# A change to a kernel

A Trainium2 kernel in Tile. Each change is traced through the code before it is run; then its result is given, and at the end why.

## The inputs

From the reference program:

~~~python
D_MODEL = 2048
BATCH = 1
SEQ = 512
DEPTH = 1
CTX_LEN = 256
GRID_W = 64
N_DIR = 2
D_MIX = D_MODEL
SSD_WIDTH = D_MIX // 2
GDN_WIDTH = D_MIX - SSD_WIDTH
SSD_HEAD_DIM = 64
SSD_HEADS = SSD_WIDTH // SSD_HEAD_DIM
SSD_GROUPS = 2
SSD_HEADS_PER_GROUP = SSD_HEADS // SSD_GROUPS
SSD_STATE = 128
SSD_CONV_DIM = SSD_WIDTH + 2 * SSD_GROUPS * SSD_STATE
GDN_HEAD_DIM = 128
GDN_HEADS = GDN_WIDTH // GDN_HEAD_DIM
GDN_CONV_DIM = 3 * GDN_WIDTH
CONV_K = 5
CHUNK = 128
EPS = 1e-6
OFF_XBC = D_MIX
OFF_DT = OFF_XBC + SSD_CONV_DIM
OFF_QKV = OFF_DT + N_DIR * SSD_HEADS
OFF_BETA = OFF_QKV + GDN_CONV_DIM
OFF_ALPHA = OFF_BETA + N_DIR * GDN_HEADS
IN_DIM = OFF_ALPHA + N_DIR * GDN_HEADS
DEPTH_2 = 2
N_MEM = 256
W_MEM = D_MODEL // 4
W_CONV = (D_MODEL - W_MEM) // 2
W_DIFF = D_MODEL - W_MEM - W_CONV
W_MIX = W_CONV + W_DIFF + W_MEM
CONV_GROUP_DIM = 128
CONV_GROUPS = W_CONV // CONV_GROUP_DIM
CONV_WIDTH = 3
DIFF_V_DIM = 128
DIFF_HALF_DIM = 64
MEM_HEAD_DIM = 128
def setup_inputs(seed=0):
    out = dict(first_inputs(seed))
    for name, value in second_inputs(seed + 1).items():
        if name != "x":
            out[name + "_2"] = value
    return out
def setup_inputs(seed=0):
    import zlib
    import numpy as np
    out = dict(_drawn_inputs(seed))
    spreads = {}
    factors = {'c_ctx': 3.634,
     'b_ada': 3.205,
     'conv_ssd_b': 5.177,
     'ssd_d': 3.224,
     'ssd_norm_w': 2.763,
     'gdn_norm_w': 4.775,
     'conv_b_2': 6.095,
     'diff_q_norm_g_2': 7.679,
     'diff_k_norm_g_2': 8.0,
     'lambda_k2_2': 5.373,
     'diff_head_norm_g_2': 7.5,
     'mem_norm_g_2': 8.0,
     'mem_q_norm_g_2': 8.0,
     'mem_k_norm_g_2': 8.0}
    for name, (base, spread) in spreads.items():
        noise = np.random.default_rng([zlib.crc32(name.encode()), seed]).standard_normal(out[name].shape)
        drawn = base * np.exp(spread * noise) if base else spread * noise
        out[name] = jnp.asarray(drawn.astype(out[name].dtype))
    for name, factor in factors.items():
        out[name] = (out[name] * factor).astype(out[name].dtype)
    return out
~~~

## The kernel

This version passes the check below. Parts that the changes do not touch are left out, as marked.

~~~python
import math
from contextlib import ExitStack, contextmanager
import numpy as np
import concourse.bass as bass
import concourse.tile as tile
# ... lines 6 to 11 stand in the diff
ADD, SUB, MUL, MAX, MIN, POW = ALU.add, ALU.subtract, ALU.mult, ALU.max, ALU.min, ALU.pow
P = 128
WPRIO = 400
D = 2048
KT = 16
EPS = 1e-6
# ... lines 18 to 21 left out
NCONST = ["ident", "LS", "US", "LI", "UI", "C32", "H32", "Y32", "C64", "H64", "Y64"]
def shape_constants():
# ... lines 24 to 26 left out
    for s in (32, 64):
# ... lines 28 to 30 left out
        m[f"H{s}"] = dia & np.where(bi % 2 == 0, i >= j, i <= j)
        m[f"Y{s}"] = (dia & np.where(bi % 2 == 1, i >= j, i <= j)).T
    cst = np.concatenate([m[n].astype(np.float32) for n in NCONST], axis=1)
    dist = np.abs(np.arange(P)[:, None] - (np.arange(896)[None, :] - 384)).astype(np.float32)
    e2 = np.zeros((P, 48), np.float32)
    e2[np.arange(48), np.arange(48)] = 1.0
    e2[64 + np.arange(48), np.arange(48)] = 1.0
    return np.concatenate([cst, dist, e2], axis=1)
NCST = len(NCONST) * P + 896 + 48
COLS = {}
_n = 0
for _name, _w in (
    ("pre", 16), ("post", 16), ("ssdn", 8), ("gdnn", 1), ("c", 16), ("cc", 16), ("bada", 48),
    ("csw", 60), ("csb", 12), ("cgw", 120), ("dsk", 8), ("ng", 32), ("mng", 32), ("cw2", 36), ("cb2", 12),
    ("dqg", 2), ("dkg", 2), ("dhg", 2), ("mqg", 2), ("mkg", 2),
):
    COLS[_name] = _n
    _n += _w
NCOLS = _n
def lay_out(inp):
    a = {k: np.asarray(v) for k, v in inp.items()}
    def tiles(v):
        return v.reshape(-1, P).T
    def fm(w):
        n = w.shape[1] // P
        return np.ascontiguousarray(w.reshape(2, 8, P, n, P).transpose(3, 0, 2, 1, 4)).reshape(n, 2, P, 1024)
    def tm(w, g):
        n = w.shape[1] // g
        return np.ascontiguousarray(w.reshape(8, 2, P, n, g).transpose(3, 0, 2, 1, 4)).reshape(n, 8, P, 2 * g)
    o = {}
    o["xT"] = np.ascontiguousarray(a["x"][0].T).reshape(KT, P, SEQ)
    o["cT"] = np.ascontiguousarray(a["ctx"][0].T.reshape(8, 2, P, CTX).transpose(0, 2, 1, 3)).reshape(8, P, 512)
    o["mT"] = np.ascontiguousarray(a["mem_2"][0].T.reshape(8, 2, P, 256).transpose(0, 2, 1, 3)).reshape(8, P, 512)
    cw2 = a["conv_w_2"].reshape(2 * 3 * 6, P).T
    dup = lambda v: np.concatenate([v, v], axis=1).T
    cols = [
        tiles(a["pre_norm_w"]), tiles(a["post_norm_w"]), tiles(a["ssd_norm_w"]), tiles(a["gdn_norm_w"]),
        tiles(a["c"]), tiles(a["c_ctx"]), tiles(a["b_ada"]), tiles(a["conv_ssd_w"]), tiles(a["conv_ssd_b"]),
        tiles(a["conv_gdn_w"]), tiles(np.repeat(a["ssd_d"][0], 64)), tiles(a["norm_g_2"]), tiles(a["mem_norm_g_2"]),
        cw2, tiles(a["conv_b_2"]), dup(a["diff_q_norm_g_2"]), dup(a["diff_k_norm_g_2"]),
        a["diff_head_norm_g_2"].T, a["mem_q_norm_g_2"].T, a["mem_k_norm_g_2"].T,
    ]
    o["cols"] = np.ascontiguousarray(np.concatenate(cols, axis=1))
    db, gb = a["ssd_dt_bias"][0], a["gdn_dt_bias"][0]
    da, ga = a["ssd_a_log"][0], a["gdn_a_log"][0]
    o["rowp"] = np.concatenate(
# ... lines 77 to 80 left out
    small = np.concatenate([w[:, 3584:3600], w[:, 6704:6712], w[:, 3600:3616], w[:, 6712:6720], w[:, 6688:6704]], axis=1)
    o["w_small"] = np.ascontiguousarray(small.reshape(2, 8, P, 64).transpose(0, 2, 1, 3)).reshape(2, P, 512)
    o["w_in"] = fm(np.concatenate([w[:, :3584], w[:, 3616:6688]], axis=1))
# ... lines 84 to 95 left out
class K:
    def __init__(self, tc, I, out):
        self.tc, self.nc, self.I, self.out = tc, tc.nc, I, out
# ... lines 99 to 105 left out
    def split(self, hi, lo, src, eng=None):
        nc = self.nc
        nc.scalar.copy(hi, src)
        (eng or nc.vector).tensor_tensor(out=lo, in0=src, in1=hi.bitcast(F32), op=SUB)
    def wpiece(self, src, n, pool=None):
        nc = self.nc
        with self.tc.high_priority(WPRIO):
            raw = self.wst.tile([P, 1024], F32, tag="wr", name="wr", bufs=3)
            hi = self.wst.tile([P, 1024], F32R, tag="wh", name="wh", bufs=2)
            lo = self.wst.tile([P, 1024], F32R, tag="wl", name="wl", bufs=2)
# ... lines 116 to 118 left out
    def proj_fm(self, outs, src, m=P):
        nc = self.nc
        for half in range(2):
            hi, lo = self.wpiece(src[half], 8 * m)
# ... lines 123 to 129 left out
    def proj_tm(self, pss, src, g, xh, xl):
        nc = self.nc
        for pc in range(8):
            hi, lo = self.wpiece(src[pc], 2 * g)
            for t, ps in enumerate(pss):
                ts = slice(t * P, (t + 1) * P)
                for k in range(2):
                    kk = 2 * pc + k
                    s = slice(k * g, (k + 1) * g)
                    nc.tensor.matmul(ps, lhsT=xh[kk][:, ts], rhs=hi[:, s], start=kk == 0, stop=False)
                    nc.tensor.matmul(ps, lhsT=xh[kk][:, ts], rhs=lo[:, s], start=False, stop=False)
                    nc.tensor.matmul(ps, lhsT=xl[kk][:, ts], rhs=hi[:, s], start=False, stop=kk == 15)
    def psum(self, tag, name=None):
        return self.pp.tile([P, 512], F32, tag=tag, name=name or tag)
    def big(self, name, dt=F32):
        return self.xy.tile([P, 512], dt, tag="xy", name=name)
    def tmp(self, name, dt=F32):
        return self.wk.tile([P, 512], dt, tag="t", name=name)
    def small(self, shape, name):
        return self.sm.tile(shape, F32, tag=f"s{int(np.prod(shape[1:]))}", name=name)
    def transposes(self, ps, src, n=4, idn=None):
# ... lines 151 to 159 stand in the diff
        nc, tc, I = self.nc, self.tc, self.I
# ... lines 161 to 167 stand in the diff
        nm = len(NCONST) * P
# ... lines 169 to 185 stand in the diff
        c0 = COLS["csw"]
        nc.vector.tensor_scalar(out=self.hcw, in0=self.cols[:, c0:c0 + 192], scalar1=0.5, scalar2=None, op0=MUL)
        self.negc = self.cp.tile([P, 48], F32, name="negc")
        nc.scalar.activation(out=self.negc, in_=self.rowp[:, 48:96], func=AF.Exp)
# ... lines 190 to 195 stand in the diff
        lm = self.wk.tile([P, 4, 64], F32, tag="t", name="lm")
        nc.vector.tensor_tensor(out=lm, in0=lamv[:, :, 0, :], in1=lamv[:, :, 1, :], op=MUL)
        ls = self.cp.tile([P, 4], F32, name="ls")
        nc.vector.tensor_reduce(out=ls, in_=lm, axis=AX.X, op=ADD)
        le = self.cp.tile([P, 4], F32, name="le")
        nc.scalar.activation(out=le, in_=ls, func=AF.Exp)
        self.nlam = self.cp.tile([P, 2], F32, name="nlam")
        self.lam_init = [0.8 - 0.6 * float(np.exp(-0.3 * l)) for l in range(2)]
        for l in range(2):
            nc.vector.scalar_tensor_tensor(
                out=self.nlam[:, l:l + 1], in0=le[:, 2 * l + 1:2 * l + 2], scalar=self.lam_init[l],
                in1=le[:, 2 * l:2 * l + 1], op0=SUB, op1=SUB)
    def rstd_cols(self, sq, n, width, out):
        nc, t = self.nc, n // P
# ... lines 210 to 218 stand in the diff
            cols = self.small([P, t], "rcols")
        self.rstd_cols(sq, n, width, cols)
        dg = self.tmp("rdiag")
        for c in range(t):
            nc.vector.tensor_scalar(out=dg[:, c * P:(c + 1) * P], in0=self.C["ident"], scalar1=cols[:, c:c + 1], scalar2=None, op0=MUL)
        ps = self.psum("g", "rs")
        nc.tensor.matmul(ps[:, :n], lhsT=self.ones, rhs=dg[:, :n], start=True, stop=True)
        nc.scalar.copy(out, ps[:, :n])
    def square_sum(self, tiles, name):
        nc = self.nc
        acc = None
        for i, t in enumerate(tiles):
            s = self.tmp("sq")
            nc.scalar.activation(out=s, in_=t, func=AF.Square)
            if acc is None:
                acc = self.wk.tile([P, 512], F32, tag="acc", name=name)
# ... lines 235 to 240 left out
    def ada_setup(self):
        nc = self.nc
        self.cc = cc = self.cp.tile([P, 32], F32, name="ccat")
        c0 = COLS["c"]
        th = self.cp.tile([P, 32], F32, name="cth")
        nc.vector.tensor_scalar(out=cc, in0=self.cols[:, c0:c0 + 32], scalar1=0.5, scalar2=None, op0=MUL)
        nc.scalar.activation(out=th, in_=cc, func=AF.Tanh)
        nc.vector.scalar_tensor_tensor(out=cc, in0=th, scalar=1.0, in1=cc, op0=ADD, op1=MUL)
        self.cs = self.cp.tile([P, KT, 4], F32R, name="cs")
# ... lines 250 to 252 left out
        self.mod = self.cp.tile([P, 32, 2], F32, name="mod")
        self.am = self.cp.tile([P, KT, 2], F32, name="am")
    def ada_chunk(self, cch):
# ... lines 256 to 266 stand in the diff
                nc.tensor.matmul(pss[h][:4], lhsT=self.cs[:, k, :], rhs=lo[:, s], start=False, stop=k == 15)
        tp = self.psum("ch", "adat")
        for h in range(2):
            rows = self.tmp("adar")
            nc.scalar.copy(rows[:4, :], pss[h][:4])
# ... lines 272 to 274 left out
        m = self.mod[:, cch * 8:(cch + 1) * 8, :]
        c0 = COLS["bada"] + cch * 8
# ... lines 277 to 279 left out
    def gate_cols(self, out):
        nc = self.nc
        acc = [self.wk.tile([P, 1024], F32, tag="gacc", name="gacc") for _ in range(2)]
        for k in range(KT):
            for h in range(2):
                w = self.wk.tile([P, 1024], F32, tag="gw", name="gw")
                nc.sync.dma_start(out=w, in_=self.I["w_ada"][4 + h, k])
                c = self.cc[:, k:k + 1]
                if k == 0:
                    nc.vector.tensor_scalar(out=acc[h], in0=w, scalar1=c, scalar2=None, op0=MUL)
                else:
                    nc.vector.scalar_tensor_tensor(out=acc[h], in0=w, scalar=c, in1=acc[h], op0=MUL, op1=ADD)
        ps = self.psum("g", "gate")
        for m in range(16):
            nc.tensor.matmul(ps[:, 2 * m:2 * m + 2], lhsT=acc[m // 8][:, (m % 8) * P:(m % 8 + 1) * P], rhs=self.ones[:, 0:2],
                             start=True, stop=True)
# ... lines 296 to 302 stand in the diff
            x = self.tmp("mT")
            nc.sync.dma_start(out=x, in_=self.I["mT"][t])
            h, lo = [self.wk.tile([P, 512], F32R, tag=n, name=n) for n in ("mh", "ml")]
            for j in range(2):
                s = slice(j * 256, (j + 1) * 256)
                g = self.col("mng", l * 16 + 2 * t + j)
                nc.scalar.activation(out=h[:, s], in_=x[:, s], func=AF.Copy, scale=g)
                nc.vector.scalar_tensor_tensor(out=lo[:, s], in0=x[:, s], scalar=g,
                                               in1=h[:, s].bitcast(F32), op0=MUL, op1=SUB)
                mh.append(h[:, s])
                ml.append(lo[:, s])
            if l == 0:
                if t == 0:
                    acc = self.wk.tile([P, 512], F32, tag="acc", name="macc")
                self.sq_add(acc, x, t == 0)
        if l == 0:
            a2 = self.tmp("macc2")
            nc.vector.tensor_tensor(out=a2[:, :256], in0=acc[:, :256], in1=acc[:, 256:], op=ADD)
# ... lines 321 to 326 stand in the diff
        self.proj_tm(pss, self.I[f"w_mkv{l}"][0], 512, mh, ml)
        kts = []
        for t in range(2):
            ss = self.small([P, 4], "mkss")
            for h in range(4):
                j = self.junk()
                nc.scalar.activation(out=j, in_=pss[t][:, h * P:(h + 1) * P], func=AF.Square,
# ... lines 334 to 340 stand in the diff
            kts.append(kt)
        gm = self.small([P, 1], "gm")
# ... lines 343 to 349 left out
        pss = [self.psum("mm", "mv") for _ in range(2)]
# ... lines 351 to 356 left out
    def junk(self):
        return self.wk.tile([P, P], F32, tag="junk", name="junk", bufs=2)
    def load_x(self):
        nc = self.nc
        self.cts, self.xts = [], []
        for t in range(8):
            m = self.wk.tile([P, 512], F32, tag="cT", name="cT")
# ... lines 364 to 370 stand in the diff
        a2 = self.tmp("cacc2")
        nc.vector.tensor_tensor(out=a2[:, :256], in0=acc[:, :256], in1=acc[:, 256:], op=ADD)
        self.rc = self.wk.tile([P, 256], F32, tag="rc", name="rc", bufs=1)
        self.rstd_bcast(a2, 256, D, self.rc)
        acc = self.square_sum(self.xts, "xacc")
        self.rx = self.wk.tile([P, 512], F32, tag="rx", name="rx")
        self.rstd_bcast(acc, 512, D, self.rx)
    def modulate(self, half):
# ... lines 379 to 381 left out
        c0 = COLS["pre"] + 8 * half
# ... lines 383 to 397 left out
    def _mod1(self, x, r, k, s, h, l):
        nc = self.nc
        sh = self.mod[:, k, s:s + 1]
# ... lines 401 to 405 left out
    def tables(self, ph, ps):
        nc, n = self.nc, ph.n
        sm = self.tmp("smt")
# ... lines 409 to 413 left out
        T = lambda name, w=48: self.tb.tile([P, w, n], F32, tag=f"tab{name}{ph.name}", name=name)
        W = lambda name, w=48: self.wk.tile([P, w, n], F32, tag="t", name=name)
        bias = self.rowp[:, 0:48].rearrange("p (c o) -> p c o", o=1).to_broadcast([P, 48, n])
# ... lines 417 to 424 left out
        nc.vector.reciprocal(out=s, in_=s)
# ... lines 426 to 468 left out
        cT = cum.rearrange("p c n -> p n c")
# ... lines 470 to 487 left out
        ps = self.psum("g", "rows")
# ... lines 489 to 505 left out
        x, acc = self.tmp("cx")[:, :tok], self.tmp("cacc")[:, :tok]
        nc.scalar.copy(x, ps)
        bias = self.hcb[:, bidx:bidx + 1] if bidx is not None else 0.0
        nc.scalar.activation(out=acc, in_=ps, func=AF.Identity, scale=w(2), bias=bias)
        L = 64 if ph.lat else 256
# ... lines 511 to 523 left out
        for ph, (ps, _, _), out in zip(phs, tg, outs):
            self.conv_silu(ps, ph, 72 + t, None, 24, out)
    def unit_tile(self, name):
        return self.wk.tile([P, 512], F32, tag=f"in{name}", name=name)
# ... lines 528 to 535 left out
    def seg(self, ph, ps, c, u, name, cols=None):
        t = self.tmp(name)
        cols = self.ucol(ph, ph.ncum, c, u, False) if cols is None else cols
# ... lines 539 to 542 left out
    def stage_a(self, ph, u, kT):
        nc = self.nc
        v4 = lambda t: t.rearrange("p (m j) -> p m j", m=4)
        tp = self.psum("g", "ktp")
        self.transposes(tp, kT)
        ss = self.small([P, 4], "kss")
# ... lines 549 to 587 left out
        nc.gpsimd.tensor_tensor(out=v4(b1), in0=self.m4("LS"), in1=self.ucol(ph, ph.be, 0, u), op=MUL)
        nc.gpsimd.tensor_tensor(out=v4(b2), in0=self.m4("US"), in1=self.ucol(ph, ph.be, 8, u), op=MUL)
# ... lines 590 to 593 left out
        nc.vector.transpose(out=At, in_=A)
        nc.sync.dma_start(out=R.At, in_=At)
# ... lines 596 to 604 stand in the diff
                    l0 = d * 64 + 16 * i + 4 * b
                    s = src[32 * b:32 * b + 32, :].rearrange("i (m j) -> m i j", m=4)[:, :, 32 * b:32 * b + 32]
                    nc.sync.dma_start(out=L[l0:l0 + 4], in_=s)
        Xf = X.rearrange("p a b -> p (a b)")
        nc.gpsimd.memset(Xf, 0.0)
        nc.gpsimd.memset(Xf[:, 0::33], 1.0)
        for j in range(31):
            r, c = 31 - j, j + 1
            t = T[:, :r * c].rearrange("p (r c) -> p r c", c=c)
# ... lines 614 to 622 left out
    def inverse(self, ph, u):
        nc = self.nc
        v4 = lambda t: t.rearrange("p (m j) -> p m j", m=4)
# ... lines 626 to 629 left out
        for d in range(2):
            x = self.wk.tile([P, 512], F32, tag=f"X{d}", name=f"X{d}")
            nc.gpsimd.memset(x, 0.0)
            for b in range(4):
                r0 = 64 * d + l0 + 4 * b
# ... lines 635 to 637 left out
        A = self.wk.tile([P, 512], F32, tag="ldA", name="ldA")
# ... lines 639 to 669 left out
    def stage_c(self, ph, u, vT, qT=None):
        nc = self.nc
        v4 = lambda t: t.rearrange("p (m j) -> p m j", m=4)
        R = ph.units[u]
        ms = [slice(m * P, (m + 1) * P) for m in range(4)]
        T = self.inverse(ph, u)
        kn = self.wk.tile([P, 512], F32, tag="ldkn", name="ldkn")
        nc.sync.dma_start(out=kn, in_=R.kn)
        ktm = self.wk.tile([P, 512], F32, tag="ldktm", name="ldktm")
# ... lines 679 to 690 left out
        if ph.lat:
# ... lines 692 to 696 left out
            cq = self.small([P, 4], "cq")
            self.rsqrt_small(cq, ssq, 1.0, 4)
            DT = self.wk.tile([P, 512], F32, tag="ldDT", name="ldDT")
# ... lines 700 to 717 left out
        for i in range(ph.n):
            for d in range(2):
                for hl, h in enumerate(heads):
                    ch = i if d == 0 else ph.n - 1 - i
                    m = ch if ph.lat else 2 * hl + ch
                    self.chunk(ph, d, h, ch, ms[m], i, T[d], kn, ke[d], vb[d], at, qd, o if ph.lat else None, done)
        if not ph.lat:
            return
        sso = self.small([P, 4], "sso")
# ... lines 727 to 737 stand in the diff
        oT = self.tmp("oT")
        nc.scalar.activation(out=oT, in_=op, func=AF.Copy, scale=self.col("gdnn"))
        nc.sync.dma_start(out=self.yd[8 + u], in_=oT)
    def chunk(self, ph, d, h, ch, m, i, T, kn, ke, vb, at, qd, o, done):
# ... lines 742 to 745 left out
        ps = self.psum("ch", f"ch")
# ... lines 747 to 775 left out
        for ph, (ps, _, _), out in zip(phs, tg, outs):
            self.conv_silu(ps, ph, t, t, 12, out)
    def ssd_states(self, g, btm, xtm, hp):
# ... lines 779 to 781 left out
        for ph in (self.pc, self.pl):
            n = ph.n
            for i in range(n - 1 if ph.lat else n):
                for d in range(2):
                    ch = i if d == 0 else n - 1 - i
                    c0 = 24 * d + 8 * g
# ... lines 788 to 792 left out
                    new = self.wk.tile([P, 512], F32, tag="hp", name="hp")
# ... lines 794 to 803 left out
    def ssd_group(self, g):
        nc, wk = self.nc, self.wk
        pl, both = self.pl, (self.pl, self.pc)
        v4 = lambda t: t.rearrange("p (m j) -> p m j", m=4)
# ... lines 808 to 815 left out
        cT = wk.tile([P, 512], F32, tag="cT", name="cT")
# ... lines 817 to 833 left out
        hp = [[None] * 4, [None] * 4]
        self.ssd_states(g, btm, xtm, hp)
        sqa = wk.tile([P, 512], F32, tag="sqa", name="sqa")
        for pr in range(4):
# ... lines 838 to 862 left out
            nc.vector.scalar_tensor_tensor(out=y, in0=xs, scalar=self.col("dsk", 4 * g + pr), in1=yd, op0=MUL, op1=ADD)
            for d in range(2):
# ... lines 865 to 870 left out
                c0 = 24 * d + 8 * g + 2 * pr
                sel = self.wk.tile([112, 2, 64], F32R, tag="sel", name="sel")
# ... lines 873 to 883 left out
        rb = self.tmp("rb")
# ... lines 885 to 892 left out
        ps = tg[0][0]
# ... lines 894 to 898 left out
    def work(self, name, bufs):
        @contextmanager
        def scope():
            with self.tc.tile_pool(name=name, bufs=1) as p:
                old, self.wk = getattr(self, "wk", None), Work(p, bufs)
                yield
                self.wk = old
        return scope()
    def block1(self):
# ... lines 908 to 912 left out
        with ExitStack() as st:
            pp = st.enter_context(tc.tile_pool(name="pp1", bufs=1, space=bass.MemoryType.PSUM))
            self.pp = Psum(pp, {"mm": 2, "mc": 1, "g": 3, "ch": 2})
            dram = lambda n, sh: self.dr.tile(sh, F32, name=n)
            self.zd, self.yd, self.rbd = dram("zd", [16, P, 512]), dram("yd", [16, P, 512]), dram("rbd", [2, P, 512])
            self.S = [[None] * GH for _ in range(2)]
            phs = []
            for name, lat, n in (("c", False, 2), ("l", True, 4)):
                ph = Ph()
                ph.name, ph.lat, ph.n, ph.tok, ph.uh, ph.ul = name, lat, n, n * P, [], []
                ph.units = [Unit() for _ in range(8 if lat else 4)]
                phs.append(ph)
            pc, pl = self.pc, self.pl = phs
# ... lines 926 to 932 stand in the diff
                for h in range(2):
# ... lines 934 to 936 left out
            self.tb = st.enter_context(tc.tile_pool(name="tb", bufs=1))
            self.zp = Work(st.enter_context(tc.tile_pool(name="zp", bufs=1)), {"zt": 2, "zu": 2})
            with self.work("wkT", {"t": 16}):
                tg = self.targets((pl, pc), "smallp")
                self.proj_fm([(t[0][:64], t[1], t[2]) for t in tg], self.I["w_small"], 64)
# ... lines 942 to 948 stand in the diff
                        self.stage_a(pl, 2 * p + j, ls[j])
                    self.stage_a(pc, p, c)
                    if p == 1:
# ... lines 952 to 962 stand in the diff
                self.z_tile(next(z))
            two = {n: 2 for n in ("inqT", "invT", "ldkn")}
            with self.work("wkC", {"t": 4, "junk": 2, "r": 3, "vn": 3, "S": 8, **two}):
# ... lines 966 to 991 left out
    def y1(self):
        nc = self.nc
        yh, yl = [], []
        rb = None
        for k in range(16):
            y = self.tmp("y1")
            nc.sync.dma_start(out=y, in_=self.yd[k])
            if k < 8:
                if k % 4 == 0:
                    rb = self.wk.tile([P, 512], F32, tag="acc", name="rbr")
# ... lines 1002 to 1008 left out
            self.split(h, l, y)
            yh.append(h)
            yl.append(l)
        return yh, yl
    def merge1(self):
        nc = self.nc
        with self.work("wkO", {"t": 5, "junk": 2, "mh": 8, "ml": 8, "acc": 2, "rO": 1, "gacc": 2, "gw": 2}):
            yh, yl = self.y1()
            gp = self.wk.tile([P, KT], F32, tag="gp", name="gp")
# ... lines 1018 to 1023 stand in the diff
                ps = self.psum("mm", "o1")
                self.proj_fm([(ps, yh, yl)], self.I["w_out"][m])
                o = self.big("O")
                nc.vector.tensor_copy(o, ps)
                self.sq_add(acc, o, m == 0)
                O.append(o)
            rO = self.wk.tile([P, 512], F32, tag="rO", name="rO")
            self.rstd_bcast(acc, 512, D, rO)
            xa = self.wk.tile([P, 512], F32, tag="acc", name="xacc")
            self.xd = [self.dr.tile([KT, P, 512], F32, name=f"xd{l}") for l in range(2)]
            self.xh, self.xl = [], []
            for k in range(16):
                xr = self.tmp("xr")
                nc.sync.dma_start(out=xr, in_=self.I["xT"][k])
                o = O[k]
                nc.vector.scalar_tensor_tensor(out=o, in0=o, scalar=gp[:, k:k + 1], in1=rO, op0=MUL, op1=MUL)
                nc.vector.tensor_tensor(out=o, in0=o, in1=xr, op=ADD)
# ... lines 1041 to 1048 stand in the diff
        g = self.col("ng", l * 16 + k)
        h, lo = self.big("xh", F32R), self.big("xl", F32R)
        nc.scalar.activation(out=h, in_=x, func=AF.Copy, scale=g)
        nc.vector.scalar_tensor_tensor(out=lo, in0=x, scalar=g, in1=h.bitcast(F32), op0=MUL, op1=SUB)
        self.xh.append(h)
        self.xl.append(lo)
        self.sq_add(acc, x, k == 0)
    def x_stats(self, acc):
        nc = self.nc
        self.rstd_bcast(acc, 512, D, self.rb2, self.rc2)
    def tm_group(self, src, g):
# ... lines 1060 to 1082 stand in the diff
            for t in range(4):
                nc.tensor.transpose(ps[:, t * P:(t + 1) * P], tmt[:, t, h * P:(h + 1) * P], self.C["ident"])
            hi = self.wk.tile([P, 512], F32R, tag=f"{name}h", name=f"{name}h")
            lo = self.wk.tile([P, 512], F32R, tag=f"{name}l", name=f"{name}l")
            if gain is None:
                nc.scalar.copy(hi, ps)
                nc.vector.tensor_tensor(out=lo, in0=ps, in1=hi.bitcast(F32), op=SUB)
            else:
                nc.scalar.activation(out=hi, in_=ps, func=AF.Copy, scale=gain)
# ... lines 1092 to 1094 left out
    def v_group(self, src):
        pss = self.tm_group(src, 384)
        v = self.wk.tile([P, 4, 384], F32, tag="vtm", name="vtm")
# ... lines 1098 to 1110 left out
    def diff_head(self, l, h, q, k, v, hl):
        nc = self.nc
        slope = 2.0 ** (-8.0 * (h + 1) / 6)
# ... lines 1114 to 1122 stand in the diff
                nc.tensor.matmul(sc, lhsT=q[0][cs, qs], rhs=k[0][cs, :], start=True, stop=False)
# ... lines 1124 to 1151 stand in the diff
        nc.vector.tensor_scalar(out=y, in0=tp, scalar1=self.col("dhg", l), scalar2=1.0 - self.lam_init[l], op0=MUL, op1=MUL)
        return y
    def mem_attention(self, l):
        nc = self.nc
        mk = [self.wk.tile([P, 2, 256], F32, tag=t, name="mk") for t in ("kh", "kl")]
        mv = [self.wk.tile([P, 512], F32, tag=t, name="mv") for t in ("qh", "ql")]
        for t in range(2):
            nc.sync.dma_start(out=mk[t], in_=self.mkd[l][:, 2 * t:2 * t + 2, :])
            nc.sync.dma_start(out=mv[t], in_=self.mvd[l][:, t, :])
# ... lines 1161 to 1168 stand in the diff
            hs = slice(h * P, (h + 1) * P)
            for t in range(4):
                nc.tensor.transpose(ps[:, t * P:(t + 1) * P], tmt[t][:, hs], self.C["ident"])
            mq = self.tmp("mq")
            nc.scalar.copy(mq, ps)
            o = self.wk.tile([P, 512], F32, tag="ao", name="mo")
            for qc in range(4):
                qs = slice(qc * P, (qc + 1) * P)
                sc = self.psum("g", "msc")[:, :256]
# ... lines 1178 to 1184 stand in the diff
                op = self.pv(p, 2, mv, hs)
                nc.vector.reciprocal(out=s, in_=s)
                nc.scalar.activation(out=o[:, qs], in_=op, func=AF.Copy, scale=s)
            tp = self.psum("g", "moT")
            self.transposes(tp, o)
            y = self.big("ym")
            nc.vector.tensor_copy(y, tp)
            ys.append(y)
        return ys
    def fm_tile(self, l, t):
        ps = self.psum("mm", "fm")
        self.proj_fm([(ps, self.xh, self.xl)], self.I[f"w_fm{l}"][t])
        e = self.wk.tile([P, 512], F32, tag="fe", name="fe")
# ... lines 1198 to 1205 left out
    def conv_group(self, l, j):
# ... lines 1207 to 1210 left out
        w = lambda k: self.col("cw2", (l * 3 + k) * 6 + j)
        y = self.big("ya")
        nc.scalar.activation(out=y, in_=x, func=AF.Identity, scale=w(1), bias=self.col("cb2", l * 6 + j))
# ... lines 1214 to 1217 left out
        self.gate(self.fm_tile(l, 18 + j), y)
        return y
# ... lines 1220 to 1227 stand in the diff
            for g in range(2):
                q = self.qk_group(l, tm[g], None, "q")
# ... lines 1230 to 1245 left out
        with self.work(f"wkP{l}", {"t": 4, "xn": 16}):
            yh, yl = self.y_split(ys)
            acc = self.wk.tile([P, 512], F32, tag="acc", name="lacc")
# ... lines 1249 to 1262 left out
    def block2(self):
        with ExitStack() as st:
            cp = self.cp2
            nm = len(NCONST) * P
# ... lines 1267 to 1272 left out
        self.pool, self.bufs = pool, bufs
    def tile(self, shape, dt, tag, name):
        return self.pool.tile(shape, dt, tag=tag, name=name, bufs=self.bufs[tag])
# ... lines 1276 to 1278 left out
    def tile(self, shape, dt, tag, name, bufs=None):
        return self.pool.tile(shape, dt, tag=tag, name=name, bufs=self.b.get(tag, bufs or 1))
def build(tc, I, out, taps=None, upto=9):
    with ExitStack() as ctx:
# ... lines 1283 to 1288 left out
        k.cp2 = ctx.enter_context(tc.tile_pool(name="cp2", bufs=1))
        k.rb2 = k.cp2.tile([P, 512], F32, name="rb2")
        k.rc2 = k.cp2.tile([P, 4], F32, name="rc2")
# ... lines 1292 to 1301 left out
    I = {n: nc.dram_tensor(n, a.shape, mybir.dt.from_np(a.dtype), kind="ExternalInput").ap() for n, a in arrays.items()}
# ... lines 1303 to 1307 left out
~~~

## The check

Each version is built for the chip and then run in the instruction-level simulator with its race detector on. The run must end, and the outputs must be finite and agree with the reference within bounds. A version can fail by a data race, a semaphore race, a deadlock, NaN or inf, wrong values, a read of memory that it has not written, or a refusal by the build. The simulator fills memory that was never written with NaN and refuses most reads of bytes that still belong to an earlier tile. Tile gives a tile its slot at its first write; tiles of one tag take their slots in the order in which the code first writes them, while other ready work may be reordered; a deadlock over slots is found when the kernel is built.

## Change 1, to the kernel above

~~~diff
--- before.py
+++ after.py
@@ -6,6 +6,7 @@
 from concourse import mybir
 F32 = mybir.dt.float32
 F32R = mybir.dt.float32r
+I32 = mybir.dt.int32
 AF = mybir.ActivationFunctionType
 ALU = mybir.AluOpType
 AX = mybir.AxisListType
@@ -151,9 +152,18 @@
         for m in range(n):
             self.nc.tensor.transpose(ps[:, m * P:(m + 1) * P], src[:, m * P:(m + 1) * P], self.C["ident"])
     def rsqrt_small(self, out, src, scale, n):
-        nc = self.nc
-        nc.gpsimd.tensor_scalar(out=out, in0=src, scalar1=scale, scalar2=EPS, op0=MUL, op1=ADD)
-        nc.gpsimd.tensor_tensor(out=out, in0=out, in1=self.mhalf[:out.shape[0], :n], op=POW)
+        v, sh = self.nc.vector, list(out.shape)
+        f = lambda t: t if len(sh) == 2 else t.rearrange("p (a b) -> p a b", a=sh[1])
+        m = int(np.prod(sh[1:]))
+        x, t = f(self.small([P, m], "rx")), f(self.small([P, m], "rt"))
+        e = f(self.sm.tile([P, m], I32, tag=f"i{m}", name="ri"))
+        v.tensor_scalar(out=x, in0=src, scalar1=scale, scalar2=EPS, op0=MUL, op1=ADD)
+        v.tensor_scalar(out=e, in0=x.bitcast(I32), scalar1=1, scalar2=None, op0=ALU.logical_shift_right)
+        v.tensor_scalar(out=out.bitcast(I32), in0=e, scalar1=-1.0, scalar2=float(0x5F3759DF), op0=MUL, op1=ADD)
+        for _ in range(3):
+            v.tensor_tensor(out=t, in0=out, in1=out, op=MUL)
+            v.scalar_tensor_tensor(out=t, in0=t, scalar=-0.5, in1=x, op0=MUL, op1=MUL)
+            v.scalar_tensor_tensor(out=out, in0=t, scalar=1.5, in1=out, op0=ADD, op1=MUL)
     def m4(self, name):
         return self.C[name].rearrange("p (o j) -> p o j", o=1).to_broadcast([P, 4, P])
     def setup(self, ctx):
@@ -161,7 +171,7 @@
         self.cp = ctx.enter_context(tc.tile_pool(name="cp", bufs=1))
         self.wst = ctx.enter_context(tc.tile_pool(name="wst", bufs=3))
         self.xy = ctx.enter_context(tc.tile_pool(name="xy", bufs=48))
-        self.sm = ctx.enter_context(tc.tile_pool(name="sm1", bufs=8))
+        self.sm = ctx.enter_context(tc.tile_pool(name="sm1", bufs=4))
         self.dr = ctx.enter_context(tc.tile_pool(name="dr", bufs=1, space=bass.MemoryType.DRAM))
         self.cols = self.cp.tile([P, NCOLS], F32, name="cols")
         nc.sync.dma_start(out=self.cols, in_=I["cols"])
@@ -169,17 +179,9 @@
         cst = self.cp.tile([P, nm], F32, name="cst")
         nc.sync.dma_start(out=cst, in_=I["cst"][:, :nm])
         self.C = {n: cst[:, i * P:(i + 1) * P] for i, n in enumerate(NCONST)}
-        e2r = self.cp.tile([P, 48], F32, name="e2r")
-        nc.sync.dma_start(out=e2r, in_=I["cst"][:, nm + 896:nm + 944])
         self.e2 = self.cp.tile([P, 48], F32R, name="e2")
-        nc.vector.tensor_copy(self.e2, e2r)
         self.ones = self.cp.tile([P, P], F32, name="ones")
         nc.vector.memset(self.ones, 1.0)
-        mh = self.cp.tile([P, 1], F32, name="mhalf")
-        nc.gpsimd.memset(mh, -0.5)
-        self.mhalf = mh.to_broadcast([P, 512])
-        self.epsc = self.cp.tile([P, 1], F32, name="epsc")
-        nc.gpsimd.memset(self.epsc, EPS)
         self.rowp = self.cp.tile([P, 96], F32, name="rowp")
         nc.sync.dma_start(out=self.rowp, in_=I["rowp"][:, :96].to_broadcast([P, 96]))
         self.hcw = self.cp.tile([P, 192], F32, name="hcw")
@@ -190,6 +192,10 @@
         nc.vector.tensor_scalar(out=self.negc, in0=self.negc, scalar1=-1.0, scalar2=None, op0=MUL)
     def lambdas(self):
         nc, I = self.nc, self.I
+        nm = len(NCONST) * P
+        e2r = self.tmp("e2r")[:, :48]
+        nc.sync.dma_start(out=e2r, in_=I["cst"][:, nm + 896:nm + 944])
+        nc.vector.tensor_copy(self.e2, e2r)
         lamr = self.tmp("lamr")
         nc.sync.dma_start(out=lamr, in_=I["rowp"][:, 96:].to_broadcast([P, 512]))
         lamv = lamr.rearrange("p (a b d) -> p a b d", a=4, b=2)
@@ -210,9 +216,7 @@
         ps = self.psum("g", "rsc")
         for c in range(t):
             nc.tensor.matmul(ps[:, 2 * c:2 * c + 2], lhsT=sq[:, c * P:(c + 1) * P], rhs=self.ones[:, 0:2], start=True, stop=True)
-        nc.scalar.activation(out=out, in_=ps[:, :2 * t].rearrange("p (t o) -> p t o", o=2)[:, :, 0],
-                             func=AF.Identity, scale=1.0 / width, bias=self.epsc)
-        nc.gpsimd.tensor_tensor(out=out, in0=out, in1=self.mhalf[:, :t], op=POW)
+        self.rsqrt_small(out, ps[:, :2 * t].rearrange("p (t o) -> p t o", o=2)[:, :, 0], 1.0 / width, t)
     def rstd_bcast(self, sq, n, width, out, cols=None):
         nc, t = self.nc, n // P
         if cols is None:
@@ -256,11 +260,12 @@
         nc = self.nc
         pss = [self.psum("g", "ada") for _ in range(2)]
         for k in range(KT):
-            raw = self.wk.tile([P, 1024], F32, tag="ar", name="ar")
-            hi = self.wk.tile([P, 1024], F32R, tag="ah", name="ah")
-            lo = self.wk.tile([P, 1024], F32R, tag="al", name="al")
-            nc.sync.dma_start(out=raw, in_=self.I["w_ada"][cch, k])
-            self.split(hi, lo, raw)
+            with self.tc.high_priority(WPRIO):
+                raw = self.wk.tile([P, 1024], F32, tag="ar", name="ar")
+                hi = self.wk.tile([P, 1024], F32R, tag="ah", name="ah")
+                lo = self.wk.tile([P, 1024], F32R, tag="al", name="al")
+                nc.sync.dma_start(out=raw, in_=self.I["w_ada"][cch, k])
+                self.split(hi, lo, raw)
             for h in range(2):
                 s = slice(h * 512, (h + 1) * 512)
                 nc.tensor.matmul(pss[h][:4], lhsT=self.cs[:, k, :], rhs=hi[:, s], start=k == 0, stop=False)
@@ -296,7 +301,7 @@
         c0 = COLS["bada"] + 32
         nc.vector.tensor_tensor(out=out, in0=ps[:, 0:32].rearrange("p (t o) -> p t o", o=2)[:, :, 0],
                                 in1=self.cols[:, c0:c0 + 16], op=ADD)
-    def mem_kv(self, l):
+    def mem_prep(self, l):
         nc = self.nc
         mh, ml, acc = [], [], None
         for t in range(8):
@@ -321,6 +326,9 @@
             self.mr = self.cp2.tile([P, 2], F32, name="mr")
             self.rstd_cols(a2, 256, D, self.mr)
             self.mkd, self.mvd = {}, {}
+        return mh, ml
+    def mem_kv(self, l, mh, ml):
+        nc = self.nc
         mkd = self.dr.tile([P, 4, 256], F32, name=f"mkd{l}")
         mvd = self.dr.tile([P, 2, 512], F32, name=f"mvd{l}")
         pss = [self.psum("mm", "mk") for _ in range(2)]
@@ -334,7 +342,7 @@
                                      scale=self.mr[:, t:t + 1], accum_out=ss[:, h:h + 1])
             r = self.small([P, 4], "mkr")
             self.rsqrt_small(r, ss, 1.0 / P, 4)
-            nc.gpsimd.tensor_scalar(out=r, in0=r, scalar1=self.mr[:, t:t + 1], scalar2=None, op0=MUL)
+            nc.vector.tensor_scalar(out=r, in0=r, scalar1=self.mr[:, t:t + 1], scalar2=None, op0=MUL)
             kt = self.tmp("mkt")
             nc.vector.tensor_tensor(out=kt.rearrange("p (h j) -> p h j", h=4), in0=pss[t].rearrange("p (h j) -> p h j", h=4),
                                     in1=r.rearrange("p (h o) -> p h o", o=1).to_broadcast([P, 4, P]), op=MUL)
@@ -364,7 +372,7 @@
             nc.sync.dma_start(out=m, in_=self.I["cT"][t])
             self.cts.append(m)
         for t in range(16):
-            m = self.big("xT") if t < 8 else self.wk.tile([P, 512], F32, tag="xT2", name="xT")
+            m = self.big("xT") if t < 9 else self.wk.tile([P, 512], F32, tag="xT2", name="xT")
             nc.sync.dma_start(out=m, in_=self.I["xT"][t])
             self.xts.append(m)
         acc = self.square_sum(self.cts, "cacc")
@@ -596,9 +604,9 @@
     def solve(self, units):
         nc = self.nc
         n = 16 * len(units)
-        L = self.wk.tile([P, 32, 32], F32, tag="solL", name="solL", bufs=1)
-        X = self.wk.tile([P, 32, 32], F32, tag="solX", name="solX", bufs=1)
-        T = self.wk.tile([P, 256], F32, tag="solT", name="solT", bufs=1)
+        L = self.wk.tile([P, 32, 32], F32, tag="solL", name="solL")
+        X = self.wk.tile([P, 32, 32], F32, tag="solX", name="solX")
+        T = self.wk.tile([P, 256], F32, tag="solT", name="solT")
         for i, u in enumerate(units):
             for d, src in ((0, u.A), (1, u.At)):
                 for b in range(4):
@@ -727,11 +735,11 @@
         for m in range(4):
             nc.scalar.activation(out=self.junk(), in_=o[:, ms[m]], func=AF.Square, accum_out=sso[:, m:m + 1])
         f = self.small([P, 4], "of")
-        nc.gpsimd.tensor_tensor(out=f, in0=cq, in1=cq, op=MUL)
-        nc.gpsimd.tensor_tensor(out=f, in0=f, in1=sso, op=MUL)
-        self.rsqrt_small(f, f, 1.0 / (P * P), 4)
-        nc.gpsimd.tensor_tensor(out=f, in0=f, in1=cq, op=MUL)
-        nc.gpsimd.tensor_scalar(out=f, in0=f, scalar1=P ** -0.5, scalar2=None, op0=MUL)
+        nc.vector.tensor_tensor(out=f, in0=cq, in1=cq, op=MUL)
+        nc.vector.tensor_tensor(out=f, in0=f, in1=sso, op=MUL)
+        f2 = self.small([P, 4], "of2")
+        self.rsqrt_small(f2, f, 1.0 / (P * P), 4)
+        nc.vector.scalar_tensor_tensor(out=f, in0=f2, scalar=P ** -0.5, in1=cq, op0=MUL, op1=MUL)
         nc.vector.tensor_tensor(out=v4(o), in0=v4(o), in1=f.rearrange("p (a o) -> p a o", o=1).to_broadcast([P, 4, P]), op=MUL)
         op = self.psum("g", "op")
         self.transposes(op, o)
@@ -926,7 +934,7 @@
             self.uch, self.ucl, self.uh, self.ul = pc.uh, pc.ul, pl.uh, pl.ul
             self.hcb = self.cp.tile([P, 12], F32, name="hcb")
             nc.vector.tensor_scalar(out=self.hcb, in0=self.cols[:, COLS["csb"]:COLS["csb"] + 12], scalar1=0.5, scalar2=None, op0=MUL)
-            with self.work("wk0", {"t": 2, "acc": 2, "rx": 1, "rc": 1, "ar": 3, "ah": 2, "al": 2, "cT": 8, "xT2": 8}):
+            with self.work("wk0", {"t": 2, "acc": 2, "rx": 1, "rc": 1, "ar": 3, "ah": 2, "al": 2, "cT": 8, "xT2": 7}):
                 self.lambdas()
                 self.ada_setup()
                 self.load_x()
@@ -942,7 +950,7 @@
                 self.tables(pl, tg[0][0])
                 self.tables(pc, tg[1][0])
             z = iter(range(16))
-            with self.work("wkA", {"t": 12, "inkT": 2, "inkTc": 1, "junk": 2, "solL": 1, "solX": 1, "solT": 1}):
+            with self.work("wkA", {"t": 10, "inkT": 2, "inkTc": 1, "junk": 2, "solL": 2, "solX": 2, "solT": 2}):
                 for p in range(4):
                     c, ls = self.pair_tiles(1, p, "kT")
                     for j in range(2):
@@ -952,11 +960,11 @@
                         self.solve(pl.units[0:4])
                 self.solve(pc.units)
                 self.solve(pl.units[4:8])
-            for _ in range(4):
+            for _ in range(5):
                 self.z_tile(next(z))
-            with self.work("wkS", {"t": 5, "hp": 10, "sel": 2}):
+            with self.work("wkS", {"t": 5, "hp": 9, "sel": 2}):
                 self.ssd_group(0)
-                for _ in range(4):
+                for _ in range(3):
                     self.z_tile(next(z))
                 self.ssd_group(1)
             for _ in range(3):
@@ -1018,6 +1026,7 @@
             self.gate_cols(gp)
             c0 = COLS["post"]
             nc.vector.tensor_tensor(out=gp, in0=gp, in1=self.cols[:, c0:c0 + KT], op=MUL)
+            mem = self.mem_prep(0)
             O = []
             acc = self.wk.tile([P, 512], F32, tag="acc", name="oacc")
             for m in range(16):
@@ -1041,8 +1050,8 @@
                 self.tap(f"X{k}", o)
                 self.next_x(0, k, o, xa)
             self.x_stats(xa)
-            self.mem_kv(0)
-            self.mem_kv(1)
+            self.mem_kv(0, *mem)
+            self.mem_kv(1, *self.mem_prep(1))
     def next_x(self, l, k, x, acc):
         nc = self.nc
         nc.sync.dma_start(out=self.xd[l][k], in_=x)
@@ -1060,23 +1069,26 @@
         pss = [self.psum("mm", "tm")[:, :g] for _ in range(4)]
         self.proj_tm(pss, src, g, self.xh, self.xl)
         return pss
-    def head_norm(self, ps, t, nseg, w, out):
+    def head_norm(self, pss, nseg, w, out):
         nc = self.nc
         n = nseg * w
-        v = out.rearrange("p (s j) -> p s j", j=w)
-        nc.scalar.activation(out=out, in_=ps, func=AF.Copy, scale=self.rc2[:, t:t + 1])
-        j = self.wk.tile([P, 512], F32, tag="t", name="hj")[:, :n]
-        nc.scalar.activation(out=j, in_=out, func=AF.Square)
-        ss = self.small([P, nseg], "hss")
-        nc.vector.tensor_reduce(out=ss, in_=j.rearrange("p (s j) -> p s j", j=w), axis=AX.X, op=ADD)
-        self.rsqrt_small(ss, ss, 1.0 / w, nseg)
-        nc.vector.tensor_tensor(out=v, in0=v, in1=ss.rearrange("p (s o) -> p s o", o=1).to_broadcast([P, nseg, w]), op=MUL)
+        ss = self.small([P, 4 * nseg], "hss")
+        v = lambda a: a.rearrange("p (s j) -> p s j", j=w)
+        for t in range(4):
+            nc.scalar.activation(out=out[:, t, :], in_=pss[t], func=AF.Copy, scale=self.rc2[:, t:t + 1])
+            j = self.wk.tile([P, 512], F32, tag="t", name="hj")[:, :n]
+            nc.scalar.activation(out=j, in_=out[:, t, :], func=AF.Square)
+            nc.vector.tensor_reduce(out=ss[:, t * nseg:(t + 1) * nseg], in_=v(j), axis=AX.X, op=ADD)
+        r = self.small([P, 4 * nseg], "hr")
+        self.rsqrt_small(r, ss, 1.0 / w, 4 * nseg)
+        for t in range(4):
+            rb = r[:, t * nseg:(t + 1) * nseg].rearrange("p (s o) -> p s o", o=1).to_broadcast([P, nseg, w])
+            nc.vector.tensor_tensor(out=v(out[:, t, :]), in0=v(out[:, t, :]), in1=rb, op=MUL)
     def qk_group(self, l, src, gain, name):
         nc = self.nc
         pss = self.tm_group(src, 384)
         tmt = self.wk.tile([P, 4, 512], F32, tag="qktm", name="qktm")[:, :, :384]
-        for t in range(4):
-            self.head_norm(pss[t], t, 6, 64, tmt[:, t, :])
+        self.head_norm(pss, 6, 64, tmt)
         res = []
         for h in range(3):
             ps = self.psum("g", "qkT")
@@ -1114,9 +1126,11 @@
         bias = self.wk.tile([P, 896], F32, tag="bias", name="bias")
         nc.gpsimd.tensor_scalar(out=bias, in0=self.dist, scalar1=-slope, scalar2=None, op0=MUL)
         o = self.wk.tile([P, 512], F32, tag="ao", name="ao")
+        ss = self.small([P, 4], "oss")
         for qc in range(4):
             qs = slice(qc * P, (qc + 1) * P)
-            ps_, s_ = [], []
+            ps_ = []
+            mx, s = self.small([P, 2], "mx"), self.small([P, 2], "ps")
             for c in range(2):
                 cs = slice(64 * c, 64 * c + 64)
                 sc = self.psum("g", "sc")
@@ -1124,28 +1138,25 @@
                 nc.tensor.matmul(sc, lhsT=q[0][cs, qs], rhs=k[1][cs, :], start=False, stop=False)
                 nc.tensor.matmul(sc, lhsT=q[1][cs, qs], rhs=k[0][cs, :], start=False, stop=True)
                 p = self.tmp("p")
-                mx = self.small([P, 1], "mx")
                 b0 = 384 - 128 * qc
+                m = mx[:, c:c + 1]
                 nc.vector.tensor_tensor_reduce(out=p, in0=sc, in1=bias[:, b0:b0 + 512], scale=1.0, scalar=-3.0e38,
-                                               op0=ADD, op1=MAX, accum_out=mx)
-                nc.gpsimd.tensor_scalar(out=mx, in0=mx, scalar1=-1.0, scalar2=None, op0=MUL)
-                s = self.small([P, 1], "ps")
-                nc.scalar.activation(out=p, in_=p, func=AF.Exp, bias=mx, accum_out=s)
+                                               op0=ADD, op1=MAX, accum_out=m)
+                nc.vector.tensor_scalar(out=m, in0=m, scalar1=-1.0, scalar2=None, op0=MUL)
+                nc.scalar.activation(out=p, in_=p, func=AF.Exp, bias=m, accum_out=s[:, c:c + 1])
                 ps_.append(p)
-                s_.append(s)
-            r0 = self.small([P, 1], "r0")
-            nc.vector.reciprocal(out=r0, in_=s_[0])
-            r1 = self.small([P, 1], "r1")
-            nc.vector.reciprocal(out=r1, in_=s_[1])
+            r = self.small([P, 2], "r")
+            nc.vector.reciprocal(out=r, in_=s)
             c1 = self.small([P, 1], "c1")
-            nc.vector.scalar_tensor_tensor(out=c1, in0=r1, scalar=self.nlam[:, l:l + 1], in1=s_[0], op0=MUL, op1=MUL)
+            nc.vector.scalar_tensor_tensor(out=c1, in0=r[:, 1:2], scalar=self.nlam[:, l:l + 1], in1=s[:, 0:1], op0=MUL, op1=MUL)
             nc.vector.scalar_tensor_tensor(out=ps_[0], in0=ps_[1], scalar=c1, in1=ps_[0], op0=MUL, op1=ADD)
             op = self.pv(ps_[0], 4, [v[:, t, :] for t in range(4)], slice(hl * P, (hl + 1) * P))
-            ss = self.small([P, 1], "oss")
-            nc.scalar.activation(out=self.junk(), in_=op, func=AF.Square, scale=r0, accum_out=ss)
-            self.rsqrt_small(ss, ss, 1.0 / P, 1)
-            nc.gpsimd.tensor_tensor(out=ss, in0=ss, in1=r0, op=MUL)
-            nc.scalar.activation(out=o[:, qs], in_=op, func=AF.Copy, scale=ss)
+            nc.scalar.activation(out=o[:, qs], in_=op, func=AF.Copy, scale=r[:, 0:1])
+            nc.scalar.activation(out=self.junk(), in_=o[:, qs], func=AF.Square, accum_out=ss[:, qc:qc + 1])
+        f = self.small([P, 4], "of")
+        self.rsqrt_small(f, ss, 1.0 / P, 4)
+        v4 = o.rearrange("p (m j) -> p m j", m=4)
+        nc.vector.tensor_tensor(out=v4, in0=v4, in1=f.rearrange("p (a o) -> p a o", o=1).to_broadcast([P, 4, P]), op=MUL)
         tp = self.psum("g", "oT")
         self.transposes(tp, o)
         y = self.big("yd")
@@ -1161,8 +1172,7 @@
         pss = self.tm_group(self.I[f"w_mq{l}"][0], 512)
         tma = self.wk.tile([P, 4, 512], F32, tag="qktm", name="mqtm")
         tmt = [tma[:, t, :] for t in range(4)]
-        for t in range(4):
-            self.head_norm(pss[t], t, 4, P, tmt[t])
+        self.head_norm(pss, 4, P, tma)
         ys = []
         for h in range(4):
             ps = self.psum("g", "mqT")
@@ -1178,7 +1188,7 @@
                 nc.tensor.matmul(sc, lhsT=mq[:, qs], rhs=mk[h // 2][:, h % 2, :], start=True, stop=True)
                 mx = self.small([P, 1], "mmx")
                 nc.vector.tensor_reduce(out=mx, in_=sc, axis=AX.X, op=MAX)
-                nc.gpsimd.tensor_scalar(out=mx, in0=mx, scalar1=-1.0, scalar2=None, op0=MUL)
+                nc.vector.tensor_scalar(out=mx, in0=mx, scalar1=-1.0, scalar2=None, op0=MUL)
                 p = self.tmp("mp")[:, :256]
                 s = self.small([P, 1], "mps")
                 nc.scalar.activation(out=p, in_=sc, func=AF.Exp, bias=mx, accum_out=s)
@@ -1220,8 +1230,8 @@
     def layer(self, l):
         nc = self.nc
         ys = [None] * 16
-        with self.work(f"wkL{l}", {"t": 6, "junk": 2, "qktm": 1, "vtm": 2, "qh": 3, "ql": 3, "kh": 3, "kl": 3,
-                                   "bias": 1, "ao": 1, "fe": 2}):
+        with self.work(f"wkL{l}", {"t": 5, "junk": 1, "qktm": 1, "vtm": 2, "qh": 3, "ql": 3, "kh": 3, "kl": 3,
+                                   "bias": 1, "ao": 2, "fe": 2}):
             gk = self.small([P, 1], "gk")
             nc.vector.tensor_scalar(out=gk, in0=self.col("dqg", l), scalar1=self.col("dkg", l), scalar2=0.125, op0=MUL, op1=MUL)
             tm = self.I[f"w_tm{l}"]
~~~

### Trace

1. Hunks in order.
- `I32` alias added.
- `rsqrt_small` becomes a bit trick plus three Newton rounds on the Vector engine. It takes two more `small` tiles per call and an I32 tile under tag `i{m}`.
- Pool `sm1` goes from 8 to 4 slots per tag.
- `e2r`, `mhalf` and `epsc` leave `setup`; `e2r` moves to `lambdas`.
- `rstd_cols` calls `rsqrt_small` on a PSUM view.
- `ada_chunk` loads get priority.
- `mem_kv` is split, and `mem_prep(0)` moves ahead of the `w_out` loop.
- A multiply on `r` moves to Vector.
- `load_x` takes 9 `big` tiles and 7 `xT2`.
- The `sol*` tags lose explicit bufs.
- `stage_c` uses a new `f2`.
- `wk0`, `wkA` and `wkS` budgets and the z counts change.
- `head_norm` handles four tiles at once; `diff_head` and `mem_attention` change; layer budgets change.

2. Is the arithmetic of `rsqrt_small` right? `x = src*scale + EPS` is positive. `e` is its bits shifted right by one. `e*-1.0 + 0x5F3759DF` is computed in fp32, because the ALU works in fp32. For x near 1, e = 0x1FC00000 = 532676608, and the result is about 1064786399, rounded to a multiple of 64. That is an error of at most a few tens of units in a mantissa of 2^23, harmless to a first guess with about 3 percent error. It fits int32. Each round computes `t = out*out`, `t = -0.5*t*x`, `out = (t+1.5)*out`, which is the Newton step. The error goes from 3e-2 to about 2e-3, then 5e-6, then fp32 level. The values are fine.

3. Operands of that helper: the shift works on int32 bits in SBUF and the other ops on fp32 views. In `rstd_cols`, `in0=src` is a single PSUM input, which the Vector engine may read, and `out` is in SBUF. No instruction has two PSUM inputs. The old line sliced `self.mhalf[:out.shape[0], :n]`, while the new tiles always have P partitions. Every printed caller passes P partitions, so nothing printed mismatches. Whether a left-out line still names `self.mhalf` or `self.epsc` is not visible.

4. How many `small` tiles are live at once, now that only four exist per tag? The tag is `f"s{int(np.prod(shape[1:]))}"`, so every [P, 4] tile is `s4`, whatever its name. `self.sm.tile(shape, F32, tag=..., name=name)` gives no bufs, so the pool's `bufs=4` holds. A call adds `rx` and `rt` of the same width; `e` lies under `i4`, apart.

5. `head_norm` with nseg 6, tag `s24`: first writes are `ss`, `rx`, `r` (by `out.bitcast(I32)`), `rt`. That is four tiles in four slots. `ss` dies after the first instruction of the helper, and the next call's `ss` comes fifth and finds that slot free. With nseg 4, tag `s16`, the count is the same.

6. `mem_kv`, tag `s4`: `ss`, `rx`, `r`, `rt`, also four. `ss` is last read by the `x` instruction. The second trip reuses it. `diff_head`: `oss`, `rx`, `f`, `rt`, four again; in its loop `mx`, `s`, `r` are three of `s2` and `c1` is `s1`. All fit.

7. `stage_c` for a latent unit, tag `s4`. Written in code order:
- `cq = self.small([P, 4], "cq")`, `self.rsqrt_small(cq, ssq, 1.0, 4)`: `ssq` (its creation is left out), `rx`, `cq`, `rt`. After it only `cq` survives.
- `sso`, filled by `accum_out=sso[:, m:m + 1]`: live are `cq`, `sso`.
- `f`, written by `out=f, in0=cq, in1=cq`: live are `cq`, `sso`, `f`. Then `in0=f, in1=sso` ends `sso`.
- `f2 = self.small([P, 4], "of2")`, then `self.rsqrt_small(f2, f, 1.0 / (P * P), 4)`. `x` takes a slot: `cq`, `f`, `rx`. `out.bitcast(I32)` gives `f2` its slot: `cq`, `f`, `rx`, `f2`. Four slots are full.
- `v.tensor_tensor(out=t, in0=out, in1=out, op=MUL)` is the first write of `rt` and needs a fifth.

8. Can one of the four be released before that write?
- `cq` is read by the later `scalar_tensor_tensor(out=f, in0=f2, scalar=P ** -0.5, in1=cq, ...)`.
- `f` is written by the same instruction and read by the multiply into `o`; it is one tile, and its release depends on all its accessors.
- `rx` is read as `in1=x` in every Newton round, after `t` is written.
- `f2` is read and rewritten in every round.

Each release depends on an instruction behind the write of `rt`, and that write waits for a release. The loop closes on itself. Under the former `bufs=8` it would have had room. Reordering cannot help, since all the dependencies are true data dependencies. The block stands behind `if not ph.lat: return`, so it runs for every latent unit.

9. Does another `self.sm` serve here? The only printed binding is the changed line in `setup`; a rebinding in left-out lines is not visible. The printed lines point to four slots.

10. Remaining places.
- `e2`: `lambdas` runs first in `wk0`, where `self.wk` exists, and fills `e2` before its later use.
- `load_x`: 9 + 7 = 16 tiles.
- z tiles: 5 + 3 + 3 equals 4 + 4 + 3, so the iterator is at the same place afterwards.
- `hp` at 9: two directions keep four states each, 8. The first context tiles are freed once their successors are made, so 9 suffices on the printed loop.
- `mem_prep(0)` holds 8 `mh` and 8 `ml`. `mem_prep(1)` is evaluated after `mem_kv(0, *mem)`, whose matmuls are already issued, so its slots come free. `macc` is consumed before `oacc` needs much of the `acc` tag.
- `wkA`: two slots fewer of `t` save 4096 bytes, the second `sol` set adds 9216. Net growth is 5120, and the total cannot be formed from the printed lines.
- `diff_head`: taking the square from `o` after scaling by 1/s gives the same norm as before; `f` then scales all four blocks, mathematically equal.

11. Weighing: the five-tile demand on `s4` in `stage_c` is certain on every schedule, and is met when the kernel is built, ahead of any value comparison. The less certain items are left-out users of `mhalf` and the space in `wkA`. The forecast is a deadlock over slots.

Verdict before the run: it deadlocks (chance of passing: 5 in 100).

### Result

The version deadlocked.

~~~text
DeadlockException: Deadlock detected!
Tile ldA_8391 (needed by I-8392, InstDMACopy from kernel.py::647) is waiting for a slot of tag 'ldA' (without tag= or offset=, a tile's tag is its name) of pool 'wkC' (bufs=1); all of that tag's slots are held by ldA_7798.
Tile X0_8379 (needed by I-8380, InstMemset from kernel.py::640) is waiting for a slot of tag 'X0' (without tag= or offset=, a tile's tag is its name) of pool 'wkC' (bufs=1); all of that tag's slots are held by X0_7786.
Tile ldktm_8446 (needed by I-8447, InstDMACopy from kernel.py::687) is waiting for a slot of tag 'ldktm' (without tag= or offset=, a tile's tag is its name) of pool 'wkC' (bufs=1); all of that tag's slots are held by ldktm_7853.
Tile ldkn_8661 (needed by I-8662, InstDMACopy from kernel.py::685) is waiting for a slot of tag 'ldkn' (without tag= or offset=, a tile's tag is its name) of pool 'wkC' (bufs=2); all of that tag's slots are held by ldkn_7851, ldkn_8444.
Tile X1_8385 (needed by I-8386, InstMemset from kernel.py::640) is waiting for a slot of tag 'X1' (without tag= or offset=, a tile's tag is its name) of pool 'wkC' (bufs=1); all of that tag's slots are held by X1_7792.
Tile rt_7690 (needed by I-7695, InstTensorTensor from kernel.py::164) is waiting for a slot of tag 's4' of pool 'sm1' (bufs=4); all of that tag's slots are held by cq_7545, of2_7688, of_7685, rx_7689.
Tile ldDT_8707 (needed by I-8708, InstDMACopy from kernel.py::708) is waiting for a slot of tag 'ldDT' (without tag= or offset=, a tile's tag is its name) of pool 'wkC' (bufs=1); all of that tag's slots are held by ldDT_7897.
Tile qkv_8249 (needed by I-8257, InstMatmult from kernel.py::128) is waiting for a slot of tag 'mm' of pool 'pp1' (bufs=2); all of that tag's slots are held by qkv_7715, qkv_8118.
Tile qkv_8250 (needed by I-8281, InstMatmult from kernel.py::128) is waiting for a slot of tag 'mc' of pool 'pp1' (bufs=1); all of that tag's slots are held by qkv_8119.
[cut]
~~~

## Trying a fix

Steps 7 and 8 found this: `rt_7690` waits for tag `s4` of `sm1` (bufs=4), held by `cq_7545`, `of_7685`, `rx_7689` and `of2_7688`. A repair must remove one live tile; running the helper in place on `f` does so and keeps four slots.

~~~diff
--- before.py
+++ after.py
@@ -738,7 +738,6 @@
         nc.vector.tensor_tensor(out=f, in0=cq, in1=cq, op=MUL)
         nc.vector.tensor_tensor(out=f, in0=f, in1=sso, op=MUL)
-        f2 = self.small([P, 4], "of2")
-        self.rsqrt_small(f2, f, 1.0 / (P * P), 4)
-        nc.vector.scalar_tensor_tensor(out=f, in0=f2, scalar=P ** -0.5, in1=cq, op0=MUL, op1=MUL)
+        self.rsqrt_small(f, f, 1.0 / (P * P), 4)
+        nc.vector.scalar_tensor_tensor(out=f, in0=f, scalar=P ** -0.5, in1=cq, op0=MUL, op1=MUL)
         nc.vector.tensor_tensor(out=v4(o), in0=v4(o), in1=f.rearrange("p (a o) -> p a o", o=1).to_broadcast([P, 4, P]), op=MUL)
         op = self.psum("g", "op")
~~~

The helper copies its source into `x` before it first writes `out`, so `f` may be both. Live at the write of `rt` are then `cq`, `f` and `rx`, and `sso` has already ended, so `rt` gets the fourth slot. The values stay the same. The later four-tile demands in `mem_kv` and `diff_head` fit without slack. The main risk is a fault the deadlock hid, in left-out `small` users, in the layer budgets or in the space of `wkA`. Chance of passing: 85 in 100.

The patched version passed the check.

The run confirms that the in-place call cures the fault: at that call `s4` now holds four live tiles. It adds no order beyond the data's and gives up only the separate `f2`; the four slots and the Vector helper stay. "A repair must remove one live tile" is too strong, since a fifth `s4` slot would also give `rt` room. The "four-tile demands" in `mem_kv` and `diff_head` do not lack slack either: `ss` has its last use when `x` is computed, so when `rt` is written only `rx`, the output and `rt` are live, three of the four slots. Hunks were not tested singly, and the patched version was not run on a chip.

## Why change 1 failed

The rule is that tiles of one tag share its slots, and each takes its slot at its first write, which, when all the slots are held, waits until a holder has had its last use. It comes from the check's text and the message. Before the change the pool had 8 slots per tag, `f` was written in place and the helper had no scratch tiles, so three live tiles were the most at that place.

On a chip. The build stops while the instructions are being ordered, so no program exists and nothing reaches a chip.

The trace in hindsight. Steps 7 and 8 decided it, and their counts hold. One sentence of step 3 is false: after the shift, the third `tensor_scalar` reads the int32 tile `e` and writes `out.bitcast(I32)`, so it does not work on fp32 views, as step 2 already implies. The verdict does not rest on it. The reason in step 8 that "all the dependencies are true data dependencies" is too wide: the first value in `f` is dead once `x` has been computed, and `f` keeps its slot only because the final product is written into the same tile. The loop stands all the same, since that product needs `f2`, and `f2` needs `rt`.

Step 5's four tiles in `head_norm` and step 6's four in `mem_kv` and in `diff_head` hold as counts of the tiles written, of which at most three need be live at once. The patched version, which keeps four slots per tag, passed with them.

The message's pool and slot count settle step 9's doubt about a rebound pool. Slots are assigned after the code has been traced, so the deadlock message also shows that no left-out line that ran stopped on a missing `mhalf` or `epsc`, which settles step 3's doubt.

Step 7's `ssq` and step 10's `hp` count rested partly on left-out lines, and the `acc` remark was a near guess. Step 10 left the space in `wkA` open. The pass of the patched version shows that the space, the nine `hp` slots and the `acc` tag suffice for the check. No second fault showed.

To carry over. When a helper gains scratch tiles under a tag shared by width while the pool's slot count is cut, count the live tiles at every call, the caller's survivors included, up to the helper's last first write. An output that is no longer written in place adds one more where the source's tile is still used after the call, as `f` is here; where the source's last use is the helper's first instruction, as with `ss` in `head_norm`, it adds none at the write of `rt`.
